# A change to a kernel

A Trainium2 kernel in raw Bass. Each change is traced through the code before it is run; then its result is given, and at the end why.

## The inputs

From the reference program:

~~~python
D_MODEL = 1024
BATCH = 1
SEQ = 512
DEPTH = 2
CHUNK = 64
Q_BLOCK = 128
MEM_LEN = 256
MLA_HEADS = 8
QK_NOPE_DIM = 64
QK_ROPE_DIM = 32
V_HEAD_DIM = 64
Q_LORA_RANK = 256
KV_LORA_RANK = 256
MLA_WIDTH = MLA_HEADS * V_HEAD_DIM
CONV_WIDTH = D_MODEL - MLA_WIDTH
CONV_TAPS = 31
IN_COLS = Q_LORA_RANK + KV_LORA_RANK + QK_ROPE_DIM + 2 * CONV_WIDTH
XA_HEADS = 4
XA_HEAD_DIM = D_MODEL // XA_HEADS
FFN_HIDDEN = ((8 * D_MODEL + 3 * 256 - 1) // (3 * 256)) * 256
ALPHA = (2.0 * DEPTH) ** 0.25
BETA = (8.0 * DEPTH) ** -0.25
ROPE_BASE = 10000.0
LN_EPS = 1e-5
RMS_EPS = 1e-6
DEPTH_2 = 1
HEAD_DIM = 64
ATTN_PAIRS = ((128, 1), (512, 4), (2048, 16))
ATTN_GROUPS = 3
ATTN_HEADS_PER_GROUP = 8
ATTN_BLOCK = 64
ROPE_THETA = 10000.0
RET_HEADS = 8
RET_QK_DIM = 64
RET_V_DIM = 128
RET_CHUNK = 128
MOE_GROUPS = 8
MOE_EXPERTS_PER_GROUP = 8
MOE_N_EXPERTS = MOE_GROUPS * MOE_EXPERTS_PER_GROUP
MOE_TOP_K = 2
MOE_HIDDEN = 512
MOE_BLOCK = 128
NORM_EPS = 1e-6
def setup_inputs(seed=0):
    out = dict(first_inputs(seed))
    for name, value in second_inputs(seed + 1).items():
        if name != "x":
            out[name + "_2"] = value
    return out
def setup_inputs(seed=0):
    import zlib
    import numpy as np
    out = dict(_drawn_inputs(seed))
    spreads = {}
    factors = {'mix_b_in': 4.368,
     'mla_q_norm': 8.0,
     'mla_kv_norm': 8.0,
     'conv_dw_b': 3.391,
     'conv_norm_g': 4.239,
     'conv_norm_b': 5.552,
     'norm_mix_w_2': 2.918,
     'b_branch_gate_2': 8.0,
     'ret_gn_w_2': 5.31,
     'norm_moe_w_2': 2.952,
     'moe_b_group_2': 6.906,
     'moe_b_expert_2': 7.187,
     'norm_final_w_2': 2.786}
    for name, (base, spread) in spreads.items():
        noise = np.random.default_rng([zlib.crc32(name.encode()), seed]).standard_normal(out[name].shape)
        drawn = base * np.exp(spread * noise) if base else spread * noise
        out[name] = jnp.asarray(drawn.astype(out[name].dtype))
    for name, factor in factors.items():
        out[name] = (out[name] * factor).astype(out[name].dtype)
    return out
~~~

## The kernel

This version passes the check below. Parts that the changes do not touch are left out, as marked.

~~~python
from contextlib import ExitStack, nullcontext
import numpy as np
import concourse.bass as bass
from concourse import mybir
F32 = mybir.dt.float32
F32R = mybir.dt.float32r
I32 = mybir.dt.int32
BF16 = mybir.dt.bfloat16
F16 = mybir.dt.float16
ALU = mybir.AluOpType
ACT = mybir.ActivationFunctionType
AX = mybir.AxisListType
P = 128
S = 512
NT = S // P
# ... lines 16 to 18 left out
BANK = 512
MEM = 256
MT = MEM // P
HEADS, NOPE, ROPE, VDIM = 8, 64, 32, 64
QKD = NOPE + ROPE
RANK = 256
# ... lines 25 to 41 left out
EXPERTS = GROUPS * PER_GROUP
EH = 512
CAP = 64
# ... lines 45 to 57 left out
SLOT = KD * BANK // 2
# ... lines 59 to 65 left out
    def then_inc(self, semaphore, by):
        return self
# ... lines 68 to 73 left out
    def wait_ge(self, semaphore, value):
        if value and self.seen.get(semaphore, 0) < value:
            self.seen[semaphore] = value
            if self.engine is not None:
                self.engine.wait_ge(self.net.handles[semaphore], value)
    def tick(self, *mark):
        semaphore = f"{self.stage}_{self.name}_done"
        self.count += 1
        self.latest = (semaphore, self.count)
        self.net.note(mark, self.latest)
        return self.net.handles.get(semaphore), 1
# ... lines 85 to 92 left out
    def matmul(self, *a, **k):
        return self.engine.matmul(*a, **k) if self.engine is not None else Nothing()
    def transpose(self, *a, **k):
        return self.engine.transpose(*a, **k) if self.engine is not None else Nothing()
    def activation(self, *a, **k):
        return self.engine.activation(*a, **k) if self.engine is not None else Nothing()
# ... lines 99 to 131 left out
    def take(self, e, *product):
        n, mark = self.free.pop(0)
        if mark is not None:
            e.wait_ge(*self.net.at(*mark))
        self.net.bank_of[product] = n
        return self.net.psum[n]
    def give(self, product, *mark):
        self.free.append((self.net.bank_of[product], mark))
class Net:
# ... lines 141 to 153 left out
    def at(self, *mark):
        return self.marks.get(mark, (None, 0)) if self.counting else self.marks[mark]
    def bank(self, *product):
        return self.psum[self.bank_of[product]] if product in self.bank_of or not self.counting else self.psum[0]
# ... lines 158 to 169 left out
        at = (self.nc.sbuf_base + 31) // 32 * 32
# ... lines 171 to 174 left out
    def rounded(self, x):
        return bass.AP(self.twins[x.tensor.name], x.offset, x.ap)
# ... lines 177 to 181 left out
        at = self.work_at + 4 * self.taken
# ... lines 183 to 195 left out
    def memory(self):
        nc = self.nc
        self.twins = {}
        self.psum = [self.ctx.enter_context(nc.psum_tensor(f"bank{i}", [P, BANK], F32)) for i in range(8)]
# ... lines 200 to 205 left out
        self.cols = self.sb("cols", [P, PC_ALL])
# ... lines 207 to 310 left out
        y_ret_0 = carve("y_ret0", NT, BANK)
# ... lines 312 to 317 left out
        v_r = carve("v_r", 2, NT, BANK)
# ... lines 319 to 348 left out
        self.hn_low, self.hn_high = carve("hn_low", NT, D, twin=True), carve("hn_high", NT, D, twin=True)
# ... lines 350 to 382 left out
        self.outs = [carve(f"outs{j}", BANK) for j in range(OUTS - 1)]
# ... lines 384 to 387 left out
        self.rows = carve("rows", D)
        self.xeT = [carve(f"xeT{j}", KD, 2, CAP) for j in range(2)]
# ... lines 390 to 394 left out
        self.outs.append(carve("outs2", BANK))
# ... lines 396 to 406 left out
        self.y_rows = nc.dram_tensor("y_rows", [2 * 2 * S, BANK], F32, kind="Internal").ap()
        self.slot_table = nc.dram_tensor("slot_table", [BLOCKS * CAP, 1], F32, kind="Internal").ap()
    def col(self, layer, c, n=1, lo=0, hi=P):
        return self.cols[lo:hi, layer * PC_LAYER + c:layer * PC_LAYER + c + n]
    def pieces(self):
# ... lines 412 to 415 left out
        def by_rows(label, w, k0, k1, c0, c1, wants_split=True, step=SLOT // BANK):
# ... lines 417 to 419 left out
        for layer in range(DEPTH):
            w = a["mix_w_in"][layer]
            by_rows("latents", w, 0, KD, 0, BANK)
# ... lines 423 to 427 left out
            for half in range(2):
                by_rows("mix out", a["mix_w_o"][layer], 0, KD, half * BANK, (half + 1) * BANK)
            by_columns("cross query", a["xa_w_q"][layer], 0, D)
            for half in range(2):
                by_rows("cross out", a["xa_w_o"][layer], 0, KD, half * BANK, (half + 1) * BANK)
            for f0, f1 in ((0, FH), (FH, FT)):
# ... lines 434 to 437 left out
                for half in range(2):
                    by_rows("ffn down", a["ffn_w_down"][layer], f0, f1, half * BANK, (half + 1) * BANK)
# ... lines 440 to 449 left out
        for half in range(2):
            by_rows("retention gate", w2in, 0, KD, GR0 + half * BANK, GR0 + (half + 1) * BANK)
        by_columns("retention q", w2in, QR0, KR0)
        by_columns("retention k", w2in, KR0, VR0)
        for half in range(2):
            by_rows("retention v", w2in, 0, KD, VR0 + half * BANK, VR0 + (half + 1) * BANK)
# ... lines 456 to 461 left out
        for half in range(2):
            by_rows("mixer out", a["w_out_2"][0], 0, KD, half * BANK, (half + 1) * BANK)
# ... lines 464 to 474 left out
        self.early = min(n for n, (label, _, _) in enumerate(plan) if label == "attention qk")
        self.split_rank, self.split_piece = {}, []
        for n, (_, _, wants_split) in enumerate(plan):
# ... lines 478 to 480 left out
    def clear_slots(self):
        self.slots = [(f"{i}", s, ()) for i, s in enumerate(self.piece_slots)]
# ... lines 483 to 495 left out
    def load_piece(self, e, n):
# ... lines 497 to 500 left out
        if n == self.up_pieces[EXPERTS - 1]["moe_w3_2"][0]:
            rows = KD // 2
            to = self.expert_piece(n)
            e.dma_start(to[:, 0:rows, :], w[:, 0:rows, :]).then_inc(*e.lands("last_w3_half_landed", "last_half"))
            e.dma_start(to[:, rows:, :], w[:, rows:, :]).then_inc(*e.lands(f"piece_{name}_landed", "landed", n))
            return
        e.dma_start(self.piece_flat(n).rearrange("p (t n) -> p t n", t=w.shape[1]), w).then_inc(*e.lands(f"piece_{name}_landed", "landed", n))
    def load_first_reused(self, e, n):
        halves = []
        for piece in (n, n + 1):
            name, _, marks = self.slots[piece]
            to, w, rows = self.expert_piece(piece), self.plan[piece][1], self.piece_rows(piece) // 2
            halves.append((piece, f"piece_{name}_landed", marks, to, w, rows))
        e.wait_ge(*self.at("half_used", 0))
        for piece, landed, _, to, w, rows in halves:
            e.dma_start(to[:, 0:rows, :], w[:, 0:rows, :]).then_inc(*e.lands(landed, "half_landed", piece))
        for piece, landed, marks, to, w, rows in halves:
            for mark in marks:
                e.wait_ge(*self.at(*mark))
            e.dma_start(to[:, rows:, :], w[:, rows:, :]).then_inc(*e.lands(landed, "landed", piece))
    def split_high(self, e, n):
        before = -1 if n == self.early else self.split_rank[n] - 3
# ... lines 523 to 525 left out
        e.activation(self.rounded(self.piece_high(n)), self.piece_flat(n), ACT.Copy).then_inc(*e.tick("high", n))
    def split_low(self, e, n):
# ... lines 528 to 530 left out
        e.tensor_tensor(self.rounded(flat), flat, self.rounded(self.piece_high(n)).bitcast(F32),
# ... lines 532 to 564 left out
    def product(self, e, out, lhs, rhs, kt, first=True, last=True):
        for k in range(kt):
            a_, b_ = lhs(k), rhs(k)
            if isinstance(a_, tuple):
                terms = [(self.rounded(x), self.rounded(y))
# ... lines 570 to 572 left out
            for n, (x, y) in enumerate(terms):
# ... lines 574 to 576 left out
    def transposes(self, e, bank, blocks, width=P, lo=0):
        for j, block in enumerate(blocks):
            ins = e.transpose(bank[:, j * width:(j + 1) * width], block, self.ident[lo:lo + width, lo:lo + width])
        return ins
    def x_all(self, k):
        return self.xT[:, k, :], self.xT_low[:, k, :]
    def x_half(self, half):
        at = slice(half * S // 2, (half + 1) * S // 2)
        return lambda k: (self.xT[:, k, at], self.xT_low[:, k, at])
    def two_by_halves_pe(self, e, n, banks, key, marks):
        for half in range(2):
# ... lines 588 to 599 left out
    def high_of(self, e, dst, src):
        return e.activation(self.rounded(dst), src, ACT.Copy)
    def low_of(self, e, dst, src, high):
        return e.tensor_tensor(self.rounded(dst), src, self.rounded(high).bitcast(F32), ALU.subtract)
    def split_in_bank(self, key, i):
        return i < 2 and key.startswith(("xT_mix", "xT_cross", "xT_ffn"))
    def open_transposes(self, e, bank, blocks):
        for j, block in enumerate(blocks):
# ... lines 608 to 623 left out
    def rows_to_T_dve(self, e, key, i, dst, low, parts=(0, 4)):
        for b in parts:
            src = self.bank(key, i, b)[:, :].rearrange("p (j c) -> p j c", j=4)
            at = (slice(None), slice(b, b + 4), slice(i * P, (i + 1) * P))
            e.wait_ge(*self.at(key, "high", i, b))
            self.low_of(e, low[at], src, dst[at]).then_inc(*e.tick(key, i, b))
    def rows_less_high_pe(self, e, key, i):
        for b in (0, 4):
# ... lines 632 to 634 left out
            e.matmul(bank[:, :].rearrange("p (j c) -> p j c", j=4), self.rounded(self.minus[:, :]),
                     self.rounded(self.xT[:, b:b + 4, i * P:(i + 1) * P]), start=False, stop=True,
# ... lines 637 to 664 left out
    def out_tile_pe(self, e, key, kt, lhs, lhs_ready, half, k0, n, i):
        rows = self.piece_rows(n)
        last = k0 + rows == kt
        bank = self.psum[self.bank_of[key, half, i]] if k0 else self.banks.take(e, key, half, i)
        e.wait_ge(*self.piece_ready(n))
        for k in range(k0, k0 + rows):
            e.wait_ge(*self.at(*lhs_ready(k)))
        self.product(e, bank[:, :], lambda k: lhs(k0 + k, i), self.piece_cols(n, 0, BANK), rows,
# ... lines 673 to 676 left out
    def project_out_pe(self, e, key, label, kt, lhs, lhs_ready, turned=None, by_tiles=2):
        starts = list(range(0, kt, SLOT // BANK))
        for half in range(2):
# ... lines 680 to 700 left out
    def add_dve(self, e, key, half, i, scale, x_from, normed):
        xs = self.x_tok[:, i, half * BANK:(half + 1) * BANK]
# ... lines 703 to 709 left out
    def project_out_dve(self, e, key, label, kt, scale, normed, x_from, after=None, begun=0, late=0):
        pieces = 2 * len(range(0, kt, SLOT // BANK))
# ... lines 712 to 745 left out
    def setup_act(self, e):
# ... lines 747 to 755 left out
        for name, dst, src in (("pos", self.pos_i, a["positions"][0].partition_broadcast(P)),
                               ("freq", self.freq, a["c_freq"]), ("cols", self.cols[:, :], a["cols"]),
# ... lines 758 to 762 left out
    def minus_act(self, e):
        e.wait_ge(*self.at("ident_landed"))
        e.activation(self.rounded(self.minus[:, :]), self.ident[:, :], ACT.Copy, scale=-1.0).then_inc(*e.tick("minus"))
# ... lines 766 to 778 left out
    def angles_dve(self, e):
# ... lines 780 to 794 left out
        for part in (PI_1, PI_2, PI_3):
            e.wait_ge(*e.own())
            e.scalar_tensor_tensor(out=angle, in0=turns, scalar=-part, in1=angle, op0=ALU.mult,
# ... lines 798 to 818 left out
        bank = self.banks.take(e, "q_turn", layer, g)
# ... lines 820 to 827 left out
        bank = self.banks.take(e, "q_swap", layer, g)
# ... lines 829 to 832 left out
    def pair_pe(self, e, layer, h):
        bank = self.banks.take(e, "q", layer, h // 2)
        cols = slice(h * NOPE, (h + 2) * NOPE)
        self.product(e, bank[:, :], lambda k: self.up_q[:, k, cols], lambda k: self.cT[:, k, :], 2).then_inc(
            *e.tick("pe", "q", layer, h // 2))
        bank = self.banks.take(e, "k", layer, h // 2)
        self.product(e, bank[:, :], lambda k: self.up_kv[:, k, cols], lambda k: self.cT[:, 2 + k, :], 2).then_inc(
# ... lines 840 to 843 left out
    def turn_act(self, e, layer, g):
        e.wait_ge(*self.at("pe", "q_turn", layer, g))
        e.wait_ge(*(self.at("q_rotated", layer, 4 * g - 1) if g else self.at("kr_rotated", layer)))
        e.activation(self.turn_raw, self.bank("q_turn", layer, g)[:, :], ACT.Copy).then_inc(*e.tick("raw", layer, g))
# ... lines 848 to 852 left out
    def head_act(self, e, layer, h):
        rows = slice(h % 2 * NOPE, (h % 2 + 1) * NOPE)
        self.heads_free(e, layer, h)
        e.wait_ge(*self.at("pe", "q", layer, h // 2))
        e.activation(self.heads_q[h % 2][0:NOPE, :], self.bank("q", layer, h // 2)[rows, :], ACT.Copy).then_inc(
            *e.tick("q_copied", layer, h))
        e.wait_ge(*self.at("pe", "k", layer, h // 2))
        e.activation(self.heads_k[h % 2][0:NOPE, :], self.bank("k", layer, h // 2)[rows, :], ACT.Copy).then_inc(
# ... lines 861 to 865 left out
    def head_dve(self, e, layer, h):
        rows = slice(h % 4 * ROPE, (h % 4 + 1) * ROPE)
# ... lines 868 to 870 left out
        e.tensor_tensor(self.heads_q[h % 2][NOPE:QKD, :], self.turn_raw[rows, :], self.turn_sin[rows, :], ALU.add).then_inc(
# ... lines 872 to 881 left out
    def mixer_pe(self, e, layer):
        e.begin(f"mixer{layer}")
        l, banks, at = layer, self.banks, self.at
        x_key = self.mixer_x(l)
        n = self.pe_piece(e, "latents")
        for i in range(NT):
# ... lines 888 to 890 left out
            self.product(e, bank[:, :], self.x_tile(i), self.piece_cols(n, 0, BANK), KD // 2, last=False).then_inc(
# ... lines 892 to 898 left out
        for i in range(NT):
            e.wait_ge(*self.piece_ready(n))
            self.product(e, self.bank("c", l, i)[:, :], lambda k: self.x_tile(i)(KD // 2 + k),
                         self.piece_cols(n, 0, BANK), KD // 2, first=False).then_inc(*e.tick("pe", "c", l, i, 1))
# ... lines 903 to 929 left out
        bank = banks.take(e, "kr_swap", l)
# ... lines 931 to 1005 left out
        bank = self.banks.take(e, "zT", layer, i)
# ... lines 1007 to 1011 left out
    def half_keys_pe(self, e, layer, u):
# ... lines 1013 to 1021 left out
        cols = self.piece_cols(n, c % 2 * P, P)
        self.product(e, self.bank("mem_k", layer, c)[:, 0:MEM], lambda k: cols(k0 + k), lambda k: self.memT[:, k0 + k, :],
# ... lines 1024 to 1028 left out
    def half_values_pe(self, e, layer, u):
# ... lines 1030 to 1038 left out
        cols = self.piece_cols(n, 0, 2 * P)
        self.product(e, self.bank("mem_v", layer, q, m)[:, 0:2 * P],
                     lambda k: self.memT[:, k0 + k, m * P:(m + 1) * P], lambda k: cols(k0 + k), KD // 2,
# ... lines 1042 to 1046 left out
    def values_act(self, e, layer, q, m):
        e.wait_ge(*self.at("pe", "mem_v", layer, q, m, KD // 2))
        e.activation(self.mem_v_early[:, m, q * 2 * P:(q + 1) * 2 * P], self.bank("mem_v", layer, q, m)[:, 0:2 * P],
                     ACT.Copy).then_inc(*e.tick("mem_v", layer, q, m))
    def keys_act(self, e, layer, c):
# ... lines 1052 to 1054 left out
        e.activation(self.mem_kT[:, c, :], self.bank("mem_k", layer, c)[:, 0:MEM], ACT.Copy).then_inc(
            *e.tick("mem_k", layer, c))
    def side_loads(self, e, layer):
        l, a = layer, self.a
        e.dma_start(self.bias_c, a["mix_b_in"][l][0:BANK].partition_broadcast(P)).then_inc(
            *e.lands("side_loads", "bias_landed", l, 0))
        e.dma_start(self.kr_low.rearrange("p (t n) -> p t n", t=KD),
                    a["mix_w_in"][l][:, BANK:BANK + ROPE].rearrange("(t p) n -> p t n", p=P)).then_inc(
# ... lines 1063 to 1067 left out
    def mixer_act(self, e, layer):
        l, at = layer, self.at
# ... lines 1070 to 1078 left out
        for i in range(NT):
            e.wait_ge(*at("c_biased", l, i))
            for n in range(2):
                half = slice(n * RANK, (n + 1) * RANK)
# ... lines 1083 to 1086 left out
        for c in range(0, CT, 2):
# ... lines 1088 to 1093 left out
            if c == 0:
                e.wait_ge(*at("pe", "kr", l))
                e.activation(self.k_ropeT[NOPE:QKD, :], self.bank("kr", l)[0:ROPE, :], ACT.Copy).then_inc(
                    *e.tick("kr_copied", l))
                for k in range(4):
                    e.wait_ge(*at("pe", "cT", l, k))
                    e.activation(self.cT[:, k, :], self.bank("cT", l, k)[:, :], ACT.Copy, scale=self.col(l, PC_QN + k)).then_inc(
                        *e.tick("cT", l, k))
        if l == 0:
            for m in range(MT):
                for b in (0, 4):
                    e.wait_ge(*at("pe", "memT", m, b))
                    e.activation(self.memT[:, b:b + 4, m * P:(m + 1) * P],
                                 self.bank("memT", m, b)[:, :].rearrange("p (j c) -> p j c", j=4), ACT.Copy).then_inc(
# ... lines 1108 to 1110 left out
        for i in range(NT):
            e.wait_ge(*at("pe", "v", l, i))
            e.activation(self.v_tok[:, i, :], self.bank("v", l, i)[:, :], ACT.Copy).then_inc(*e.tick("v_tok", l, i))
        steps = [(h, i) for h in range(HEADS) for i in range(NT)]
        for n in range(len(steps) + 3):
# ... lines 1116 to 1125 left out
            if 1 <= n <= len(steps):
# ... lines 1127 to 1129 left out
                e.activation(pr[:, 0:end], pr[:, 0:end], ACT.Copy, scale=st[:, 3:4]).then_inc(*e.tick("p_scaled", l, n - 1))
            if 2 <= n <= len(steps) + 1:
                h, i = steps[n - 2]
                e.wait_ge(*at("pe", "pT", l, n - 2))
                e.activation(self.probsT[(n - 2) % 3][:, 0:i + 1, :],
                             self.bank("pT", l, n - 2)[:, 0:(i + 1) * P].rearrange("p (j c) -> p j c", c=P),
                             ACT.Copy).then_inc(*e.tick("pT", l, n - 2))
# ... lines 1137 to 1154 left out
    def mixer_dve(self, e, layer):
        l, at = layer, self.at
# ... lines 1157 to 1162 left out
        for i in range(NT):
# ... lines 1164 to 1170 left out
            for n in range(2):
                part = self.c_tok[:, i, n * RANK:(n + 1) * RANK]
                e.tensor_scalar(part, part, self.root[:, i, n:n + 1], None, ALU.mult).then_inc(
# ... lines 1174 to 1238 left out
        bank = self.bank("zT", layer, i)
# ... lines 1240 to 1279 left out
        l, banks, at = layer, self.banks, self.at
# ... lines 1281 to 1354 left out
    def project_out_act(self, e, label, kt, begun=0):
        for _ in range(begun, 2 * len(range(0, kt, SLOT // BANK))):
            self.act_piece(e, label)
    def cross_act(self, e, layer):
        e.begin(f"cross{layer}")
        l, at, a = layer, self.at, self.a
# ... lines 1361 to 1371 left out
        for j in range(KD // 2):
# ... lines 1373 to 1375 left out
            e.activation(self.qT[:, c, :], self.bank("xq", l, c)[:, :], ACT.Copy).then_inc(*e.tick("xq", l, c))
        steps = [(h, i) for h in range(XH) for i in range(NT)]
        for n in range(len(steps) + 3):
# ... lines 1379 to 1386 left out
            if 2 <= n < len(steps) + 2:
                h, i = steps[n - 2]
                if n % 2:
                    e.wait_ge(*at("pe", "xpT", l, n - 2))
                    e.activation(self.xprobsT[h % 2][:, :, i * P:(i + 1) * P],
                                 self.bank("xpT", l, n - 2)[:, 0:MEM].rearrange("p (m c) -> p m c", m=MT),
                                 ACT.Copy).then_inc(*e.tick("xpT", l, n - 2))
# ... lines 1394 to 1404 left out
        l, at = layer, self.at
# ... lines 1406 to 1456 left out
    def ffn_pe(self, e, layer):
        e.begin(f"ffn{layer}")
        l, banks = layer, self.banks
        for part, f0, f1 in (("a", 0, FH), ("b", FH, FT)):
# ... lines 1461 to 1481 left out
            self.project_out_pe(e, f"ffn{l}{part}", "ffn down", f1 - f0,
                                lambda k, i: (self.hidT[:, k, i * P:(i + 1) * P], self.hidT_low[:, k, i * P:(i + 1) * P]),
                                lambda k: ("hid_split", l, f0 + k),
                                (lambda i: self.ffn_turned_pe(e, l, i)) if part == "b" else None,
# ... lines 1486 to 1493 left out
        banks = [self.banks.take(e, "a_qk", 0, n) for n in range(2)]
# ... lines 1495 to 1497 left out
        for half in range(2):
# ... lines 1499 to 1524 left out
    def xn_less_high_pe(self, e, i):
        for b in (0, 4):
            out = self.bank("xn", i, b)[:, :].rearrange("p (j c) -> p j c", j=4)
            high = self.rounded(self.residues(self.xT, b, i)).rearrange("p j r a -> p j a r")
            e.wait_ge(*self.at("minus"))
            e.wait_ge(*self.at("xn_high", i, b))
            for j in range(4):
                ins = e.matmul(out[:, j, :].rearrange("p (a r) -> p a r", r=DIL), self.rounded(self.minus[:, :]),
# ... lines 1533 to 1550 left out
    def ffn_act(self, e, layer):
        e.begin(f"ffn{layer}")
        l, at, a = layer, self.at, self.a
        for part, f0, f1 in (("a", 0, FH), ("b", FH, FT)):
# ... lines 1555 to 1567 left out
            if part == "b":
# ... lines 1569 to 1571 left out
            self.project_out_act(e, "ffn down", f1 - f0, 1 if part == "b" and l + 1 == DEPTH else 0)
# ... lines 1573 to 1585 left out
    def ffn_dve(self, e, layer):
        e.begin(f"ffn{layer}")
        l, at = layer, self.at
        for part, f0, f1 in (("a", 0, FH), ("b", FH, FT)):
# ... lines 1590 to 1601 left out
            if part == "a":
# ... lines 1603 to 1652 left out
    def swapped(self, b):
        other = b + 1 - b % 2 * 2
        return slice(b * 32, (b + 1) * 32), slice(other * 32, (other + 1) * 32)
    def rotate_dve(self, e, pair, n):
        buf = (self.qs, self.ks)[n // NG][pair % 2][:, n % NG, :]
        bank = self.bank("a_qk", pair, n)
# ... lines 1659 to 1674 left out
    def gate_item_pe(self, e, n):
        half, part, label = n // 4, n % 2, "retention gate"
# ... lines 1677 to 1679 left out
        piece = self.held[part]
        e.wait_ge(*self.piece_ready(piece))
        for i in tiles:
            bank = self.bank(label, half, i) if part else self.banks.take(e, label, half, i)
            self.product(e, bank[:, :], lambda k: self.x_tile(i)(part * KD // 2 + k), self.piece_cols(piece, 0, BANK),
                         KD // 2, first=(part == 0), last=(part == 1)).then_inc(*e.tick("pe", label, half, i, part))
            if part:
# ... lines 1687 to 1689 left out
    def item_pe(self, e, pair, item):
# ... lines 1691 to 1708 left out
        if n == 0:
            self.held = [self.pe_piece(e, "attention v") for part in range(2)]
        bank, x = self.banks.take(e, "a_v", pair, n), self.x_tile(n)
        for part, piece in enumerate(self.held):
            rows = self.piece_rows(piece)
            e.wait_ge(*self.piece_ready(piece))
            ins = self.product(e, bank[:, 0:VCOLS], lambda k: x(part * rows + k), self.piece_cols(piece, 0, VCOLS), rows,
                               first=(part == 0), last=(part == 1))
            if part == 0 and n == NT - 1:
# ... lines 1718 to 1723 left out
    def gate_item_act(self, e, n):
        half, label = n // 4, "retention gate"
# ... lines 1726 to 1728 left out
        for i in ((0, 1) if n % 4 < 2 else (2, 3)):
            e.wait_ge(*self.at("pe", label, half, i, 1))
            e.activation(self.y_ret[half][:, i, :], self.bank(label, half, i)[:, :], ACT.Copy).then_inc(
                *e.tick("r_gate_copied", half, i))
    def item_act(self, e, pair, item):
# ... lines 1734 to 1738 left out
        if kind == "qk":
# ... lines 1740 to 1747 left out
            e.activation(self.raws[u % 3], self.bank("a_qk", pair, n)[:, :], ACT.Copy).then_inc(*e.tick("a_raw", pair, n))
# ... lines 1749 to 1752 left out
        e.activation(self.vs[pair % 2][:, n, :], self.bank("a_v", pair, n)[:, 0:VCOLS], ACT.Copy).then_inc(
# ... lines 1754 to 1804 left out
    def scores_pe(self, e, n, pair, r):
        q, k_, mine = self.qs[pair % 2], self.ks[pair % 2], slice(r * P, (r + 1) * P)
# ... lines 1807 to 1809 left out
        heads = [slice(hh * AHD, (hh + 1) * AHD) for hh in range(2)]
        for hh, lo in enumerate(heads):
            e.matmul(near[hh][:, :], q[lo, 0, mine], k_[lo, 0, :], start=True, stop=True)
        for g in (1, 2):
            for hh, lo in enumerate(heads):
# ... lines 1815 to 1826 left out
        bank = self.banks.take(e, "apT", n, 2)
# ... lines 1828 to 1830 left out
    def results_pe(self, e, n, pair, r):
        v = self.vs[pair % 2]
        bank = self.banks.take(e, "ay", pair) if r == 0 else self.bank("ay", pair)
# ... lines 1834 to 1837 left out
        for j, (g, tile) in enumerate(tiles):
# ... lines 1839 to 1849 left out
        a, at = self.a, self.at
# ... lines 1851 to 1880 left out
        at = 4 * ((2 * n + hh) % 4)
        return self.small[:, at:at + 4]
    def turned_act(self, e, n):
        if n:
            e.wait_ge(*self.at("pe", "ay", n - 1))
        for hh in range(2):
            e.wait_ge(*self.at("pe", "apT", n, hh))
            e.activation(self.aprobsT[hh][:, 0:4, :], self.bank("apT", n, hh)[:, :].rearrange("p (j c) -> p j c", j=4),
                         ACT.Copy).then_inc(*e.tick("apT", n, hh))
        e.wait_ge(*self.at("pe", "apT", n, 2))
        for hh in range(2):
            e.activation(self.aprobsT[hh][:, 4:6, :],
                         self.bank("apT", n, 2)[:, 2 * hh * P:2 * (hh + 1) * P].rearrange("p (j c) -> p j c", j=2),
                         ACT.Copy).then_inc(*(e.tick("apT", n, 2) if hh else e.tick()))
# ... lines 1895 to 1940 left out
    def tokens_by_pe(self, e, label, done):
        for half in range(2):
            for i in range(NT):
                self.banks.take(e, label, half, i)
            for k0 in (0, KD // 2):
                n = self.pe_piece(e, label)
                for i in range(NT):
                    e.wait_ge(*self.piece_ready(n))
                    self.product(e, self.bank(label, half, i)[:, :], lambda k: self.x_tile(i)(k0 + k),
                                 self.piece_cols(n, 0, BANK), KD // 2, first=(k0 == 0), last=(k0 > 0)).then_inc(
# ... lines 1951 to 1958 left out
        bank = self.banks.take(e, "rs", h, j)
# ... lines 1960 to 1967 left out
        banks, at = self.banks, self.at
# ... lines 1969 to 1998 left out
        bank = self.banks.take(e, label, c4)
# ... lines 2000 to 2016 left out
    def retention_act(self, e):
        e.begin("retention")
        at = self.at
# ... lines 2020 to 2036 left out
        for half in range(2):
# ... lines 2038 to 2046 left out
        for half in range(2):
# ... lines 2048 to 2050 left out
            for i in range(NT):
                e.wait_ge(*at("pe", "retention v", half, i, KD // 2))
                e.activation(self.v_r[half][:, i, :], self.bank("retention v", half, i)[:, :],
                             ACT.Copy).then_inc(*e.tick("r_v", half, i))
            if half == 0:
                self.decay_exp_act(e, 4)
        for h in range(RH):
# ... lines 2058 to 2060 left out
            for i in range(NT):
                dst = self.head_rows(i, h)
                e.wait_ge(*at("r_centered", h, i))
                e.activation(dst, dst, ACT.Copy, scale=self.root[:, h % 4, i:i + 1]).then_inc(*e.tick("r_out", h, i))
            if h + 5 in self.tables_late:
                self.decay_exp_act(e, h + 5)
    def raw_act(self, e, label, c4):
# ... lines 2068 to 2072 left out
        e.activation(self.raw_r[c4 % 2], self.bank(label, c4)[:, :], ACT.Copy,
# ... lines 2074 to 2103 left out
        at = (NT - 1 - j) * P
# ... lines 2105 to 2110 left out
    def retention_dve(self, e):
        e.begin("retention")
        at = self.at
# ... lines 2114 to 2153 left out
        for half in range(2):
            rows = self.y_ret[half]
            e.wait_ge(*at("r_gate", half))
            e.wait_ge(*at("ret_norm", "gain"))
            e.tensor_tensor(rows, rows, self.row(self.gain[:, half * BANK:(half + 1) * BANK], BANK), ALU.mult).then_inc(
# ... lines 2159 to 2216 left out
        banks, at = self.banks, self.at
# ... lines 2218 to 2250 left out
    def merge_act(self, e):
        e.begin("merge")
        at = self.at
        for c0, branch in self.merge_groups():
            self.act_piece(e, f"{branch}'s gate")
            for c in (c0, c0 + 1):
# ... lines 2257 to 2261 left out
                e.activation(self.merge_gate(c, branch), self.bank("m_gate", branch, c)[:, :], ACT.Sigmoid,
                             bias=self.cols[:, at_:at_ + 1]).then_inc(*e.tick("m_gate", branch, c))
# ... lines 2264 to 2275 left out
    def merge_dve(self, e):
        e.begin("merge")
        at = self.at
# ... lines 2279 to 2299 left out
        def normed(i):
            self.rms_dve(e, i, self.hn_low[:, i, :], self.moe_gain, "moe_norm", ("moe_gain_landed",), KD)
# ... lines 2302 to 2306 left out
        banks, at = self.banks, self.at
        W = GROUPS + EXPERTS
        bank = banks.take(e, "router")
# ... lines 2310 to 2321 left out
        bank = banks.take(e, "rank")
# ... lines 2323 to 2333 left out
        bank = self.banks.take(e, key)
# ... lines 2335 to 2339 left out
        bank = self.banks.take(e, "count")
# ... lines 2341 to 2345 left out
    def rows_to_T_pe_f32(self, e, i):
        for b in (0, 4):
            bank = self.banks.take(e, "hnT", i, b)
            e.wait_ge(*self.at("moe_norm", "rms", i))
            self.transposes(e, bank, [self.hn_low[:, i, (b + j) * P:(b + j + 1) * P] for j in range(4)]).then_inc(
                *e.tick("pe", "hnT", i, b))
            self.banks.give(("hnT", i, b), "hnT", i, b)
    def router_act(self, e):
        e.begin("router")
        a, at = self.a, self.at
# ... lines 2356 to 2363 left out
        for i in range(NT):
            self.square_act(e, i, self.hn_high[:, i, :], "moe_norm", ("merge_out", "added", 1, i))
# ... lines 2366 to 2370 left out
    def hn_high_act(self, e, i):
        self.high_of(e, self.hn_high[:, i, :], self.hn_low[:, i, :]).then_inc(*e.tick("hn_high", i))
    def hn_split_dve(self, e, i):
        e.wait_ge(*self.at("pe", "hnT", i, 4))
        e.wait_ge(*self.at("hn_high", i))
        self.low_of(e, self.hn_low[:, i, :], self.hn_low[:, i, :], self.hn_high[:, i, :]).then_inc(*e.tick("hn_split", i))
    def hn_turned_act(self, e, i):
        for b in (0, 4):
            e.wait_ge(*self.at("pe", "hnT", i, b))
            e.activation(self.xT[:, b:b + 4, i * P:(i + 1) * P],
                         self.bank("hnT", i, b)[:, :].rearrange("p (j c) -> p j c", j=4), ACT.Copy).then_inc(
# ... lines 2382 to 2406 left out
        at = self.at
# ... lines 2408 to 2459 left out
        at = self.at
# ... lines 2461 to 2485 left out
        at = self.at
# ... lines 2487 to 2525 left out
        e.scalar_tensor_tensor(out=self.slot_f[n], in0=bg, scalar=float(CAP), in1=rk, op0=ALU.mult,
                               op1=ALU.add).then_inc(*e.tick())
        e.wait_ge(*e.own())
        e.tensor_copy(self.slot_i[n], self.slot_f[n]).then_inc(*e.tick("slots", n))
    def gather_pe(self, e, q):
        ch = self.chosen[q % 2]
        for half in range(2):
            bank = self.banks.take(e, "rows", q, half)
            e.wait_ge(*self.at("chosen", q))
            for i in range(NT):
                e.wait_ge(*self.at("hn_split", i))
            for i in range(NT):
                for part, hn in enumerate((self.hn_high, self.hn_low)):
                    ins = e.matmul(bank[:, :], self.rounded(ch[:, i, :, :].rearrange("p a c -> p (a c)")),
                                   self.rounded(hn[:, i, half * BANK:(half + 1) * BANK]),
                                   start=(i == 0 and part == 0), stop=(i == NT - 1 and part == 1))
            ins.then_inc(*e.tick("pe", "rows", q, half))
            self.banks.give(("rows", q, half), "rows", q, half)
    def rows_T_pe(self, e, q):
        for half in range(2):
            bank = self.banks.take(e, "xeT", q, half)
            e.wait_ge(*self.at("rows", q, half))
            self.transposes(e, bank, [self.rows[:, half * BANK + j * P:half * BANK + (j + 1) * P] for j in range(4)]
                            ).then_inc(*e.tick("pe", "xeT", q, half))
            self.banks.give(("xeT", q, half), "xeT", q, half)
    def hidden_pe(self, e, n, wg, wu):
        self.banks.take(e, "hidden", n)
        for half in range(2):
            e.wait_ge(*self.at("xeT", n // 2, half))
        if n:
            return self.hidden_sum_pe(e, n, wg, wu, range(KD))
# ... lines 2557 to 2559 left out
    def hidden_sum_pe(self, e, n, wg, wu, ks):
        bank, x = self.bank("hidden", n), self.xeT[n // 2 % 2]
        for k in ks:
            for part, w in ((0, wg), (1, wu)):
                ins = e.matmul(bank[part * CAP:(part + 1) * CAP, :], x[:, k, n % 2, :], w(k),
# ... lines 2565 to 2570 left out
        bank = self.banks.take(e, "ehidT", n)
# ... lines 2572 to 2575 left out
    def out_pe(self, e, n, wd):
        bank, hT = self.banks.take(e, "out", n), self.ehidT[n % 2]
        e.wait_ge(*self.at("ehidT", n))
        for k in range(EH // P):
            for half in range(2):
                ins = e.matmul(bank[half * CAP:(half + 1) * CAP, :], hT[:, k, :],
                               wd[:, k, half * BANK:(half + 1) * BANK], start=(k == 0), stop=(k == EH // P - 1))
# ... lines 2583 to 2586 left out
    def upper(self, pieces):
        views = [self.expert_piece(p) for p in pieces]
        rows = KD // len(views)
        return lambda k: views[k // rows][:, k % rows, :]
    def experts_pe(self, e):
# ... lines 2592 to 2598 left out
        self.add_slot("tail", self.tail_pair, ("pe", "m_branch", "retention", KD - 1))
        self.add_slot("mT", self.mT_pair, ("merge_out", "summed", 1, NT - 1))
        self.add_slot("01", p01, piece[0], piece[1])
        self.add_slot("20", p2h0, piece[2], high[0])
        self.add_slot("12", h12, high[1], high[2])
        self.add_slot("xT", self.xT[:, :, :].rearrange("p k s -> p (k s)"), ("pe", "router"))
        assert len(self.slots) == self.dense + FIRST_PIECES
        self.gather_pe(e, 0)
        self.rows_T_pe(e, 0)
        self.count_pe(e)
        self.upper_pe(e, 0)
        self.upper_pe(e, 1)
        self.hidden_T_pe(e, 0)
        self.lower_pe(e, 0)
        self.gather_pe(e, 1)
        self.rows_T_pe(e, 1)
        self.hidden_T_pe(e, 1)
        self.lower_pe(e, 1)
        for n in range(3, EXPERTS - 1):
            if n % 2 == 0:
                self.gather_pe(e, n // 2)
            self.upper_pe(e, n - 1)
            if n % 2 == 0:
                self.rows_T_pe(e, n // 2)
            if n == 5:
                self.slot_index_pe(e)
            if n > 3:
                self.lower_pe(e, n - 2)
            self.hidden_T_pe(e, n - 1)
        last = EXPERTS - 1
        self.lower_pe(e, last - 2)
        self.upper_pe(e, last - 1)
# ... lines 2631 to 2634 left out
    def last_upper_pe(self, e, ex):
# ... lines 2636 to 2638 left out
        for half in range(2):
            e.wait_ge(*self.at("xeT", ex // 2, half))
# ... lines 2641 to 2649 left out
        bank = self.banks.take(e, "slot_index")
# ... lines 2651 to 2658 left out
        self.hidden_pe(e, ex, self.upper(gate), self.upper(up))
        for piece in gate + up:
            self.release(e, piece)
    def lower_pe(self, e, ex):
        d = self.down_pieces[ex]
        e.wait_ge(*self.at("landed", d))
        self.out_pe(e, ex, self.expert_piece(d))
        self.release(e, d)
    def rows_act(self, e, q):
        for half in range(2):
            e.wait_ge(*self.at("pe", "rows", q, half))
            e.activation(self.rows[:, half * BANK:(half + 1) * BANK], self.bank("rows", q, half)[:, :],
                         ACT.Copy).then_inc(*e.tick("rows", q, half))
    def silu_act(self, e, n):
        e.wait_ge(*self.at("pe", "hidden", n))
        if n >= 2:
            e.wait_ge(*self.at("hidden", n - 2))
        e.activation(self.silus[n % 2], self.bank("hidden", n)[0:CAP, :], ACT.Silu).then_inc(*e.tick("e_silu", n))
    def hidden_T_act(self, e, n):
        e.wait_ge(*self.at("pe", "ehidT", n))
        e.activation(self.ehidT[n % 2].rearrange("p a b -> p (a b)"), self.bank("ehidT", n)[:, 0:4 * CAP],
                     ACT.Copy).then_inc(*e.tick("ehidT", n))
    def out_act(self, e, n):
# ... lines 2682 to 2685 left out
            e.wait_ge(*self.at("slots", 1))
        e.activation(self.outs[n % OUTS], self.bank("out", n)[:, :], ACT.Copy).then_inc(*e.tick("out", n))
    def out_pool(self, e, n, semaphore):
        e.wait_ge(*self.at("out", n))
        if n:
            e.wait_ge(*self.at("stored", n - 1))
        e.indirect_dma_start(out=self.y_rows[:, :], in_=self.outs[n % OUTS], in_offset=None,
                             out_offset=bass.IndirectOffsetOnAxis(ap=self.slot_index[:, n:n + 1], axis=0),
                             bounds_check=2 * 2 * S - 1, oob_is_err=False).then_inc(
            *e.lands(f"{semaphore}{n % OUTS}", "stored", n))
    def experts_pool(self, e):
        e.begin("experts")
        e.wait_ge(*self.at("no_rows"))
        e.wait_ge(*self.at("router_tables", "iota"))
        for n in range(2):
            e.wait_ge(*self.at("slots", n))
            for i in range(NT):
# ... lines 2703 to 2706 left out
        for at in range(2 * NT):
# ... lines 2708 to 2713 left out
    def gates_act(self, e):
        e.wait_ge(*self.at("g8"))
        e.activation(self.g8, self.g8, ACT.Exp).then_inc(*e.tick("g8_exp"))
        e.wait_ge(*self.at("apart"))
        e.activation(self.v4[5], self.v4[5], ACT.Exp).then_inc(*e.tick("apart_exp"))
    def experts_act(self, e):
        e.begin("experts")
        self.rows_act(e, 0)
        self.silu_act(e, 0)
        self.hidden_T_act(e, 0)
        self.silu_act(e, 1)
        self.out_act(e, 0)
        self.rows_act(e, 1)
        self.hidden_T_act(e, 1)
        self.out_act(e, 1)
        self.gates_act(e)
        for n in range(3, EXPERTS - 1):
            if n % 2 == 0:
                self.rows_act(e, n // 2)
            self.silu_act(e, n - 1)
            if n > 3:
                self.out_act(e, n - 2)
            self.hidden_T_act(e, n - 1)
        last = EXPERTS - 1
        self.out_act(e, last - 2)
        self.silu_act(e, last - 1)
# ... lines 2740 to 2744 left out
    def rows_T_dve(self, e, q):
        for half in range(2):
            e.wait_ge(*self.at("pe", "xeT", q, half))
            e.tensor_copy(self.xeT[q % 2][:, 4 * half:4 * half + 4, :, :].rearrange("p a b c -> p (a b c)"),
                          self.bank("xeT", q, half)[:, :]).then_inc(*e.tick("xeT", q, half))
# ... lines 2750 to 2760 left out
        for half in range(2):
# ... lines 2762 to 2764 left out
        e.tensor_copy(self.slot_index, self.bank("slot_index")[:, 0:BLOCKS]).then_inc(*e.tick("slot_index"))
    def experts_dve(self, e):
        e.begin("experts")
        for n in range(EXPERTS + 1):
            if 0 < n < EXPERTS and n % 2 == 0:
                e.wait_ge(*self.at("local"))
                if n >= 4:
                    e.wait_ge(*self.at("pe", "rows", n // 2 - 2, 1))
                self.chosen_dve(e, n // 2, self.local[:, :, n:n + 2])
            if n == 0:
                self.ranked_dve(e)
                self.picks_dve(e, 0)
                self.picks_dve(e, 1)
            if n >= 1:
                self.hidden_dve(e, n - 1)
# ... lines 2780 to 2789 left out
                self.gates_dve(e)
    def more_pe(self, e):
        e.begin("more")
        views = self.more_views
        for j in range(MORE):
            n = EXPERTS + j
            if j % 2 == 0:
                self.gather_pe(e, n // 2)
                self.rows_T_pe(e, n // 2)
            e.wait_ge(*self.at("more_landed", j, 2))
            self.hidden_pe(e, n, *[lambda k, w=w: w[:, k, :] for w in views[0:2]])
            self.hidden_T_pe(e, n)
            self.out_pe(e, n, views[2])
    def more_act(self, e):
        e.begin("more")
        for j in range(MORE):
            n = EXPERTS + j
            if j % 2 == 0:
                self.rows_act(e, n // 2)
            self.silu_act(e, n)
            self.hidden_T_act(e, n)
            self.out_act(e, n)
    def more_dve(self, e):
        e.begin("more")
        for j in range(MORE):
            n = EXPERTS + j
            if j % 2 == 0:
# ... lines 2817 to 2819 left out
    def chosen_dve(self, e, q, local):
        for i in range(NT):
            e.tensor_tensor(self.rounded(self.chosen[q % 2][:, i, :, :]),
                            self.from_far.unsqueeze(1).broadcast_to([P, 2, CAP]),
                            local[:, i, :].unsqueeze(2).broadcast_to([P, 2, CAP]),
                            ALU.is_equal).then_inc(*(e.tick("chosen", q) if i == NT - 1 else e.tick()))
    def more_chosen_dve(self, e, first):
        q = first // 2
        e.wait_ge(*self.at("pe", "rows", q - 2, 1))
        for n in (first, first + 1):
            base = float(n * CAP)
            for i in range(NT):
                ch, tmp = self.chosen[q % 2][:, i, n - first, :], self.e15[:, i, 0:CAP]
                e.wait_ge(*e.own())
                e.tensor_scalar(self.rounded(ch), self.slot_order, base, self.slot_f[0][:, i:i + 1], ALU.add,
                                ALU.is_equal).then_inc(*e.tick())
                e.wait_ge(*e.own())
                e.tensor_scalar(tmp, self.slot_order, base, self.slot_f[1][:, i:i + 1], ALU.add, ALU.is_equal).then_inc(*e.tick())
                e.wait_ge(*e.own())
                e.tensor_tensor(self.rounded(ch), self.rounded(ch).bitcast(F32), tmp, ALU.add).then_inc(
# ... lines 2840 to 2844 left out
    def more_sp(self, e):
        for j in range(MORE):
            for n, (view, name) in enumerate(zip(self.more_views, ("moe_w1_2", "moe_w3_2", "moe_w2_2"))):
# ... lines 2848 to 2857 left out
    def further(self, e, body):
        e.wait_ge(*self.at("more"))
        before, latest = dict(e.seen), e.latest
        with e.branch(self.more_i[0:1, MORE:MORE + 1]):
            body(e)
            e.wait_ge(*self.at("pe", "out", EXPERTS + MORE - 1))
            e.wait_ge(*self.at("out", EXPERTS + MORE - 1))
            e.wait_ge(*self.at("hidden", EXPERTS + MORE - 1))
            e.wait_ge(*self.at("stored", EXPERTS + MORE - 1))
            e.wait_ge(*self.at("more_landed", MORE - 1, 2))
        e.seen, e.latest = before, latest
    def combine_act(self, e):
        e.begin("combine")
        e.wait_ge(*self.at("pe", "rows", EXPERTS // 2 - 1, 1))
        e.dma_start(self.last_gain, self.a["norm_final_w_2"].partition_broadcast(P)).then_inc(
            *e.lands("last_norm_load", "last_norm", "gain"))
        for i in range(NT):
            self.square_act(e, i, self.results[i], "last_norm", ("combined", i, 1), ("stored", EXPERTS - 1))
    def combine_pool(self, e):
        e.begin("combine")
        for i in range(NT):
            self.root_pool(e, i, 1, "last_norm", i)
# ... lines 2880 to 2895 left out
        self.banks = Banks(self)
# ... lines 2897 to 2948 left out
    def sync(self, e):
        last_up = max(n for n, (label, _, _) in enumerate(self.plan) if label == "ffn up")
# ... lines 2951 to 3009 left out
        for lo, half in blocks:
# ... lines 3011 to 3072 left out
def arranged(inputs):
    arrays = {n: np.ascontiguousarray(inputs[n]) for n in _DIRECT}
    arrays["cols"] = columns(inputs)
# ... lines 3076 to 3097 left out
~~~

## The check

Each version is built for the chip and then run in the instruction-level simulator with its race detector on. The run must end, and the outputs must be finite and agree with the reference within bounds. A version can fail by a data race, a semaphore race, a deadlock, NaN or inf, wrong values, a read of memory that it has not written, or a refusal by the build. The simulator fills memory that was never written with NaN and refuses most reads of bytes that still belong to an earlier tile.

## Change 1, to the kernel above

~~~diff
--- before.py
+++ after.py
@@ -2691,7 +2691,7 @@
             e.wait_ge(*self.at("stored", n - 1))
         e.indirect_dma_start(out=self.y_rows[:, :], in_=self.outs[n % OUTS], in_offset=None,
                              out_offset=bass.IndirectOffsetOnAxis(ap=self.slot_index[:, n:n + 1], axis=0),
-                             bounds_check=2 * 2 * S - 1, oob_is_err=False).then_inc(
+                             bounds_check=2 * 2 * S - 1, oob_is_err=False, compute_op=ALU.add).then_inc(
             *e.lands(f"{semaphore}{n % OUTS}", "stored", n))
     def experts_pool(self, e):
         e.begin("experts")
~~~

### Trace

1. One hunk, in `out_pool`: the indirect scatter from `self.outs[n % OUTS]` (SBUF, [128, 512] F32) to `self.y_rows` (DRAM, [2*2*512, 512] = 2048 rows of 512 F32) gains `compute_op=ALU.add`. Indices `slot_index[:, n:n+1]`, bound 2047, wait marks and semaphore `{semaphore}{n % OUTS}` are unchanged.

2. Legality. The transfer is issued by `out_pool` on the Pool queue, with source and destination both F32, so no cast is involved. The Trainium skill's DMA page ties per-element accumulate to SWDGE, the GpSimd path, and says it applies to indirect transfers too. Engine and dtype therefore give no ground for refusal.

3. Concurrent accumulates. Do two of them overlap in flight? For n = 0 the waits are `at("out", 0)`. For n = 1 the line `e.wait_ge(*self.at("stored", n - 1))` waits for store 0, and every later trip waits for its predecessor the same way, up to the last block. Each read-modify-write has landed before the next is issued. The wait that kept plain stores apart also covers the added reads of the destination, so this race question closes.

4. Repeated indices in one DMA. The same page says a duplicate row in one accumulate keeps one addend only. Sources are 128 partitions: 64 slots times two column halves, since `out_pe` writes `bank[half * CAP:(half + 1) * CAP, :]`. The destination has 2 picks x 512 tokens x 2 halves = 2048 rows, matching `bounds_check=2 * 2 * S - 1`. So each pick of a token owns its own row per half, and unfilled slots can be dropped by `oob_is_err=False`. By this layout, no sum over blocks is needed: one row receives one value. Duplicates do not arise on the printed shapes.

5. What the added operation reads. Before the change a row was overwritten: y[r] = out. Now it is y[r] = y[r] + out. Who writes y[r] first? `y_rows` is `nc.dram_tensor("y_rows", [2 * 2 * S, BANK], F32, kind="Internal")`, so no input fills it. The printed lines name it at that declaration and at `out=self.y_rows[:, :]`. No printed line stores zeros into it.

6. Could the wait `e.wait_ge(*self.at("no_rows"))` in `experts_pool` stand for a clear of `y_rows`? It comes before the waits on `at("slots", n)` and the loop over NT tiles, whose bodies (2703 to 2706) are left out. The other Internal tensor, `slot_table` of [BLOCKS * CAP, 1], needs a default entry for slots that no token fills, so that the bounds check skips them; the name and place fit that table. The line producing "no_rows" is left out, so this is not proved, but nothing printed ties it to `y_rows`.

7. Would the passing kernel need zeros in `y_rows`? With overwrite, 512 tokens times 2 picks times 2 halves gives 2048 stores onto 2048 rows, each filled once, and overflow beyond CAP = 64 goes to the further blocks guarded by `further`. Every row is complete without a clear. A clear of 2048 x 2048 bytes = 4 MiB would be pure cost.

8. Run the first trip: n = 0, index r for a filled slot. The accumulate reads y[r], never written, which the simulator holds as NaN; NaN + out = NaN lands in y[r]. A middle trip, n = 30, finds its own untouched rows and does the same. The last trip likewise. The ordering by "stored" does not help, since earlier trips wrote different rows.

9. Where it goes: `combine_act` squares into `self.results[i]` after `("combined", i, 1)`, and the combination follows `("stored", EXPERTS - 1)`. If the stored rows enter that sum, a gate multiplied by NaN stays NaN, and the last norm carries it along each token's row. The lines that read `y_rows` back are left out, yet the scatter has no other use.

10. Weighing: engine, order and index uniqueness hold. The one certain fault on the printed lines is the added read of unwritten DRAM, filled with NaN, which meets every filled slot from block 0 on. It would first appear as NaN values rather than as a refused stale-tile read. The forecast is NaN; a left-out clear of `y_rows` is the remaining doubt.

Verdict before the run: it produces NaN or inf (chance of passing: 10 in 100).

### Result

The version produced NaN or inf.

~~~text
NonfiniteError: y_rows has 131072 nan elements, 100%
~~~

## Trying a fix

Step 8 found it: `compute_op=ALU.add` reads `y_rows` before anything wrote it. The 131072 NaN elements equal 256 rows of 512, likely one left-out read in the combination. Zeros must land before store 0; the off-diagonal quarter of `self.ident` supplies them without taking space.

~~~diff
--- before.py
+++ after.py
@@ -2687,4 +2687,5 @@
         e.activation(self.outs[n % OUTS], self.bank("out", n)[:, :], ACT.Copy).then_inc(*e.tick("out", n))
     def out_pool(self, e, n, semaphore):
+        e.wait_ge(*self.at("y_cleared", BANK // CAP - 1))
         e.wait_ge(*self.at("out", n))
         if n:
@@ -2719,4 +2720,10 @@
     def experts_act(self, e):
         e.begin("experts")
+        e.wait_ge(*self.at("ident_landed"))
+        y_view = self.y_rows.rearrange("(p r) c -> p r c", p=CAP)
+        zeros = self.ident[0:CAP, CAP:2 * CAP].unsqueeze(1).broadcast_to([CAP, 2 * 2 * S // CAP, CAP])
+        for u in range(BANK // CAP):
+            e.dma_start(y_view[:, :, u * CAP:(u + 1) * CAP], zeros).then_inc(
+                *e.lands("last_norm_load", "y_cleared", u))
         self.rows_act(e, 0)
         self.silu_act(e, 0)
@@ -2869,4 +2876,5 @@
     def combine_act(self, e):
         e.begin("combine")
+        e.wait_ge(*self.at("y_cleared", BANK // CAP - 1))
         e.wait_ge(*self.at("pe", "rows", EXPERTS // 2 - 1, 1))
         e.dma_start(self.last_gain, self.a["norm_final_w_2"].partition_broadcast(P)).then_inc(
~~~

Eight column strips of 64 cover all 2048 rows with zeros, and every store waits for the eighth mark, so each add starts from 0. `combine_act` waits too, before it reuses `last_norm_load`. The risks are the left-out bookkeeping of `lands`, the form of `self.ident`, and whether the build takes the broadcast source in a DMA. Together they leave moderate doubt, but passing is likelier than not. Chance of passing: 77 in 100.

The patched version passed the check.

The pass confirms that filling `y_rows` with zeros before the first add cures the NaN, with the accumulate kept; the patched version was not run on a chip. Store 0 now waits for all eight clears, and the clears add 4 MiB of writes. The new wait in `combine_act` keeps the reuse of `last_norm_load` ordered; no run tested it alone. That `self.ident` holds zeros off its diagonal rests on left-out lines, and the pass bears it out.

## Why change 1 failed

The deciding rule comes from two places: the check's text (unwritten memory is NaN) and the Trainium skill's DMA page (an accumulate reads its destination and writes it later). Before the change the same scatter overwrote its rows and never read them, so the stores themselves needed no clear of `y_rows`.

A chip would be harmed too (not run): the add would take whatever DRAM held there, and give wrong sums unless that was zero, even where no NaN appears.

The trace in hindsight. The forecast was right, for the right cause. Steps 5 and 8 decided it, and both hold.

Step 6 guessed that "no_rows" belongs to `slot_table`; its producer is left out. Step 9 rested on left-out lines that read `y_rows` back. Step 7's claim that each row is filled exactly once is an inference from the layout.

The results settle the doubt of step 10: the failing version had no clear of `y_rows` that took effect before the adds, at least on the elements that the message checked, and the patched version, which adds one, passed. That pass also agrees with the index uniqueness of step 4, at least on the check's inputs, without proving it.

To carry over. When a DMA store is changed to an accumulating one, find the line that initialises every destination row before the first add; a buffer that was only ever overwritten usually has none.
